# Hybrid transformer block: linear recurrence, windowed attention, feed-forward and embedding gate

A Trainium2 kernel in raw Bass, and a series of changes to it. Each change is traced through the code, then its result is given.

The kernel runs one block over 1024 tokens of width 1024, with hand-placed buffers and one instruction list for each engine. Weight pieces arrive as halves in four `stage` slots. The Scalar engine writes a high part to `w_hi`, Pool or the Vector engine subtracts it to get `w_lo`, and the Tensor engine multiplies in three passes. Attention runs over eight units of two 64-token chunks, with softmax shared by the Vector, Scalar and Pool engines while recurrence output groups are interleaved. The feed-forward part handles its first block directly and the later blocks with seven products each, adding results into `xT`. Counting semaphores such as `w_high`, `w_split`, `pt_done`, `sq_used` and `ffn_ready` order every hand-over.

## The inputs

The reference program's inputs, by name, type and shape:

~~~text
x: float32 [1, 1024, 1024]
p: float32 [1, 1, 1024, 256]
g_mix: float32 [1, 1024]
w_in: float32 [1, 1024, 1792]
w_conv: float32 [1, 4, 512]
b_conv: float32 [1, 512]
w_lru_a: float32 [1, 8, 64, 64]
b_lru_a: float32 [1, 512]
w_lru_i: float32 [1, 8, 64, 64]
b_lru_i: float32 [1, 512]
lru_lambda: float32 [1, 512]
sinks: float32 [1, 8]
g_lru_out: float32 [1, 512]
g_attn_out: float32 [1, 512]
w_out: float32 [1, 1024, 1024]
g_ffn: float32 [1, 1024]
w_ff1: float32 [1, 1024, 4096]
w_ff2: float32 [1, 4096, 1024]
g_ple: float32 [1, 1024]
w_ple_gate: float32 [1, 1024, 1024]
w_ple_proj: float32 [1, 256, 1024]
g_final: float32 [1024]
~~~

## The kernel

This version passes the check below. Parts that the changes do not touch are left out, as marked.

~~~python
from contextlib import ExitStack
import numpy as np
import concourse.bass as bass
from concourse import mybir
F32 = mybir.dt.float32
F32R = mybir.dt.float32r
ALU = mybir.AluOpType
ACT = mybir.ActivationFunctionType
AX = mybir.AxisListType
P = 128
SEQ = 1024
D = 1024
KD = D // P
HALF = SEQ // 2
LRU = D // 2
LT = LRU // P
ATT = D // 2
HD = 64
NQ, NKV = 8, 2
CHUNK = 64
KVW = NKV * HD
IN_W = 2 * LRU + ATT + 2 * KVW
FF = 4 * D
PLE = 256
EPS = 1e-6
NEG_INF = -1e30
UNITS = SEQ // (2 * CHUNK)
PAD = CHUNK
PIECE = 2048
HP = PIECE // 2
QP = HP // 2
STAGES = 4
IN_PIECES = IN_W // 256
OUT_PIECES = 4
FF_BLOCK = 256
FF_BLOCKS = FF // FF_BLOCK
GATE_PIECES = D // 256
PARTS = ((0, HALF), (HALF, HALF // 2), (HALF + HALF // 2, HALF // 2))
LAST = len(PARTS) - 1
FF_FIRST = IN_PIECES + OUT_PIECES
GATE_FIRST = FF_FIRST + 2
IN_GROUPS = 4 * IN_PIECES
L_GROUPS = 16
A_GROUPS = 16
L0 = IN_GROUPS
A0 = L0 + L_GROUPS
MAIN_GROUPS = A0 + A_GROUPS
IN_BANKS = 4
OUT_BANKS = 3
A_BANKS = (1, 2, 0, 3)
FIRST_FF = (1, 2, 0, 3)
GATE_AT = [5, 9, 13, 17]
H_MIX, H_LRU, H_ATT, H_PLE = 0, 16, 24, 32
SS_MIX, SS_LRU, SS_ATT, SS_FFN, SS_PLE, SS_FIN = 0, 2, 4, 6, 8, 10
SQ_TILES = [8, 8, 4, 4, 4, 4, 8, 8, 8, 8] + [12, 4, 4]
SQ_BY = [sum(SQ_TILES[:n + 1]) for n in range(len(SQ_TILES))]
RING = 2
GATE_TOKENS = (PARTS[0], (HALF, HALF), PARTS[1], PARTS[2])
CELLS = [(m, t) for t in (0, 1) for m in range(4)] + [(m, 0) for m in range(4, KD)] + [
    (m, t) for t in (2, 3) for m in range(4, KD)]
LATE_CELLS = [c for c in CELLS if c[1] > 0]
GATE_BANKS = (0, 1, 5, 6)
SP_STORES, ACT_STORES = (slice(0, 2), slice(4, 6)), (slice(2, 4), slice(6, 8))
POOL_OUT, DVE_OUT = (6, 7), range(6)
RING_FREE = 2
PRODUCTS = 7
VEC = {}
# ... lines 68 to 71 left out
NVEC = sum(v.stop - v.start for v in VEC.values())
def build(nc, x, p, vectors, gates_w, w_in, w_out, w_ff1, w_ff2, w_ple_gate, w_ple_proj, alibi, out):
    ctx = ExitStack()
    with ctx:
        KB = 1024
        base = -(-(nc.sbuf_base) // 32) * 32
        def at(name, offset, shape, dt=F32):
            return nc.alloc_sbuf_tensor_at(name, shape, dt, offset=base + offset)
        def sem(name):
            return ctx.enter_context(nc.semaphore(name))
        XT, HH, HL, WH, WL, ST = 0, 32 * KB, 64 * KB, 96 * KB, 112 * KB, 128 * KB
        T, Y, G, Q = 144 * KB, 160 * KB, 176 * KB, 192 * KB
        KV = 208 * KB
# ... lines 85 to 154 left out
        bank = [ctx.enter_context(nc.psum_tensor(f"bank{i}", [P, HALF], F32)) for i in range(8)]
# ... lines 156 to 192 left out
        def half(hf):
            return slice(hf * HALF, (hf + 1) * HALF)
        def w1_quarter(ring, q):
            return ring[:, FF_FIRST % 2, :].rearrange("p (k m c) -> p k m c", k=KD, m=2)[
                :, LT * (q // 2):LT * (q // 2 + 1), q % 2, :]
        def left(i, w, c):
            return (w1_quarter(w, 0), c[:, 1], c[:, 0], w1_quarter(w, 1), c[:, 2], w1_quarter(w, 2),
                    w1_quarter(w, 3))[i]
        def right(i, h, t):
            return (h[:, 0:LT, half(1)], t[2], t[1], t[3], h[:, LT:KD, half(0)], h[:, LT:KD, half(1)], t[4])[i]
        def unit_tile(u):
            return ring_tile(sq, SQ_BY[SS_ATT - 1] + u)
        def raw_h(k, hf):
            return raw[k // LT][hf][:, k % LT, :]
        def q_tile(j, hf):
            return qT[:, hf * 8:(hf + 1) * 8, j, :]
        def lx(j):
            return lane[:, j + 1, :]
        def yl(j):
            return lane[:, j, :]
        def v_win(c):
            return (v_first, v_second)[c // 8], c % 8
        def by_chunk(ap):
            return ap.rearrange("p (c q) -> p c q", q=CHUNK)
        def slot(n):
            return n % 2
# ... lines 219 to 230 left out
        def piece_free(eng, n):
            if n < IN_PIECES:
                eng.wait_ge(main_done, 4 * (n + 1))
            elif n < IN_PIECES + 2:
                eng.wait_ge(main_done, L0 + 8 * (n - IN_PIECES + 1))
            else:
                eng.wait_ge(main_done, A0 + 12 + 4 * (n - IN_PIECES - 2))
        def tokens(part):
            return slice(PARTS[part][0], sum(PARTS[part]))
        def span(n):
            return (half(n % 2), HALF) if n < SS_FIN else (tokens(n - SS_FIN), PARTS[n - SS_FIN][1])
        def ring_tile(ring, q):
            return ring[:, q % RING, :] if q < SQ_BY[SS_FIN] else ring[:, q % RING, 0:PARTS[LAST][1]]
        def result(k, part):
            return xT[:, k, tokens(part)]
        def cell(q):
            m, t = CELLS[q]
            first, width = GATE_TOKENS[t]
            return m, t, slice(first, first + width), width
# ... lines 250 to 254 left out
        def cell_square(q):
            return sq2[:, (SQ_BY[SS_FIN - 1] + q) % RING, 0:cell(q)[3]]
# ... lines 257 to 270 left out
        def _(sp):
            def load_x(i):
                hf, k = i // 4, 2 * (i % 4)
                sp.dma_start(xT[:, k:k + 2, half(hf)], x.rearrange("(k p) t -> p k t", p=P)[:, k:k + 2, half(hf)]
                             ).then_inc(x_in[i], 16)
            def load_half(s, src):
                if s >= STAGES:
                    sp.wait_ge(w_split, s - STAGES + 1)
                sp.dma_start(stage[:, s % STAGES, :], src).then_inc(stage_in[s % STAGES], 16)
            def load_piece(n, w, i):
                for h in range(2):
                    load_half(2 * n + h, w[i, h])
# ... lines 283 to 303 left out
            def load_w1(b):
                for h in range(2):
                    sp.dma_start(w_raw[:, FF_FIRST % 2, h * HP:(h + 1) * HP], w_ff1[b, h]).then_inc(w1_in, 16)
            def load_w2(b):
                sp.wait_ge(ff2_done, 16 * b)
                for h in range(2):
                    sp.dma_start(w_raw[:, (FF_FIRST + 1) % 2, h * HP:(h + 1) * HP], w_ff2[b, h]).then_inc(w2_in, 16)
            sp.wait_ge(ff1_done, 4)
            load_w1(1)
# ... lines 313 to 340 left out
        def _(pool):
# ... lines 342 to 345 left out
            pool.affine_select(out=ident[:, :], in_=ident[:, :], compare_op=ALU.not_equal, fill=1.0,
                               base=0, pattern=[[-1, P]], channel_multiplier=1).then_inc(consts, 1)
            def low(s):
                n = s // 2
                pool.wait_ge(w_high, s + 1)
                o = (s % 2) * HP
                lo, hi = w_lo[:, slot(n), o:o + HP], w_hi[:, slot(n), o:o + HP]
                pool.tensor_tensor(lo, stage[:, s % STAGES, :], hi, ALU.subtract).then_inc(w_split, 1)
            def sums(n, ring, total):
                for i in range(SQ_TILES[n]):
                    add_square(pool, n, i, ring, total)
            def probs(u):
                pool.wait_ge(den_done, u + 1)
                e = prob[:, u % 2, :].rearrange("p (b k) -> p b k", k=P)
                pool.tensor_tensor(e, e, den[:, u % 2, :].unsqueeze(2).to_broadcast([P, 8, P]),
                                   ALU.mult).then_inc(p_ready, 1)
            pool.wait_ge(w_split, 1)
            low(1)
            for i in range(2, KD):
                add_square(pool, SS_MIX + 1, i, sq, acc)
            low(2)
            low(3)
            pool.wait_ge(gw_high, 1)
            pool.tensor_tensor(gw_lo[:, :, :, :], gate_w[:, :, :, :], gw_hi[:, :, :, :], ALU.subtract
# ... lines 370 to 372 left out
                    pool.wait_ge(gates_done, 4 * j)
                for hf in range(2):
                    pool.wait_ge(gx_high, 2 * j + hf + 1)
                    pool.tensor_tensor(gx_lo[:, half(hf)], yl(j)[:, half(hf)], gx_hi[:, half(hf)], ALU.subtract
                                       ).then_inc(gx_low, 1)
            for n in range(2, IN_PIECES):
                low(2 * n)
                low(2 * n + 1)
                if n - 2 < LT:
                    gate_input_low(n - 2)
                if n == 5:
                    sums(SS_LRU, sq, acc)
                    sums(SS_LRU + 1, sq, acc)
            low(2 * 7)
            low(2 * 7 + 1)
            probs(0)
            probs(1)
            low(2 * 8)
            low(2 * 8 + 1)
            for u in range(2, UNITS):
                if u == 6:
                    low(2 * 9)
                    low(2 * 9 + 1)
                probs(u)
            low(2 * 10)
            low(2 * 10 + 1)
            sums(SS_FFN, sq, acc)
            def w1_low(b):
                done = 4 * b - 4
                a11, a21, a12, a22 = (w1_quarter(w_raw, q) for q in range(4))
                s1, s2, s4 = (s_raw[:, i] for i in range(3))
                pool.wait_ge(w1_in, 32 * b)
                pool.tensor_tensor(s1, a21, a22, ALU.add).then_inc(s_made, 1)
                pool.wait_ge(s_made, done + 1)
                pool.tensor_tensor(s2, s1, a11, ALU.subtract).then_inc(s_made, 1)
# ... lines 408 to 415 left out
            def w2_low(b):
                for h in range(2):
                    o = slice(h * HP, (h + 1) * HP)
                    pool.wait_ge(w2_high, 2 * b + (h - 1))
                    pool.tensor_tensor(w_lo[:, (FF_FIRST + 1) % 2, o], w_raw[:, (FF_FIRST + 1) % 2, o],
                                       w_hi[:, (FF_FIRST + 1) % 2, o], ALU.subtract).then_inc(w2_split, 1)
            low(2 * FF_FIRST + 3)
            pool.wait_ge(w_split, 2 * FF_FIRST + 4)
            w1_low(1)
            w2_low(1)
# ... lines 426 to 430 left out
            sums(SS_PLE, sq2, acc2)
            low(2 * GATE_FIRST)
            low(2 * GATE_FIRST + 1)
            low(2 * (GATE_FIRST + 1))
            low(2 * (GATE_FIRST + 1) + 1)
            sums(SS_PLE + 1, sq2, acc2)
            def final_add(q):
# ... lines 438 to 455 left out
        def _(pe):
            def passes(o, whi, wlo, hh, hl, first, last, onto=False):
                pe.matmul(o, whi, hh, start=first, stop=False, skip_group_check=onto)
                pe.matmul(o, whi, hl, start=False, stop=False, skip_group_check=onto)
                return pe.matmul(o, wlo, hh, start=False, stop=last, skip_group_check=onto)
# ... lines 461 to 494 left out
            def sum_rows(n, total, b):
                pe.wait_ge(sq_used, SQ_BY[n])
                if n >= 1:
                    pe.wait_ge(rms_done, n)
                tok, width = span(n)
                pe.matmul(bank[b][:, 0:width], ones[:, :], total[:, tok], start=True, stop=True
                          ).then_inc(ss_done, 1)
# ... lines 502 to 524 left out
            def scores(u):
                pe.wait_ge(main_free, IN_GROUPS - (0 if u >= UNITS // 2 else 2))
                if u >= 1:
                    pe.wait_ge(s_read, 2 * u)
# ... lines 529 to 540 left out
            def turn_p(u):
                pe.wait_ge(p_ready, u + 1)
                for g in range(NKV):
                    if u >= 1:
                        pe.wait_ge(pt0_read if g == 0 else pt1_read, u)
                    else:
                        pe.wait_ge(vt_read, 4)
                    for i in range(4):
                        last = pe.transpose(bank[6 + g][:, i * P:(i + 1) * P],
                                            prob[:, u % 2, (4 * g + i) * P:(4 * g + i + 1) * P], ident[:, :])
                    last.then_inc(pt_done, 1)
            def values(u):
                pe.wait_ge(pt0_read, u + 1)
                pe.wait_ge(pt1_read, u + 1)
                if u >= 1:
                    pe.wait_ge(o_read, u)
# ... lines 557 to 583 left out
            for u in range(UNITS):
                if u == UNITS - 2:
                    pe.wait_ge(s_read, 2 * UNITS)
                    sum_rows(SS_ATT, acc, 4)
                for i in range(2):
# ... lines 589 to 597 left out
            for g in range(A_GROUPS):
                hf, n, m = g // 8, (g % 8) // 4, g % 4
                if g == 3:
                    pe.wait_ge(o_read, UNITS)
                group(A0 + g, IN_PIECES + 2 + n, LT, m, hf, LT, H_ATT + 4 * hf if n == 0 and m == 0 else None,
                      hf == 0 and m == 0)
                if g == 1:
                    sum_rows(SS_ATT + 1, acc, 5)
                if g == 8:
                    sum_rows(SS_FFN, acc, 7)
            n1, n2 = FF_FIRST % 2, (FF_FIRST + 1) % 2
            def product(b, i):
                o = bank[(0, 1, 3, 2, 3, 0, 2)[i]][:, :]
# ... lines 611 to 619 left out
                for k in range(LT):
                    last = passes(o, whi[:, k, :], wlo[:, k, :], hh[:, k, :], hl[:, k, :], i < 4 and k == 0, k == LT - 1,
                                  i >= 4)
                last.then_inc(prod_done, 1)
# ... lines 624 to 636 left out
            pe.sem_inc(y_added, 4)
            pe.wait_ge(rms_done, SS_ATT + 2)
            pe.wait_ge(w_split, 2 * (FF_FIRST + 1))
            for hf in range(2):
                for m in range(2):
                    pe.wait_ge(relu_done, 2 * hf + m + 1)
                pe.wait_ge(main_free, A0 + (14, 16)[hf])
                for k, m in [(k, m) for k in range(KD) for m in range(2)]:
                    if m == 0:
                        pe.wait_ge(ffn_ready, KD * hf + k + 1)
                    c = k * 256 + m * P
                    last = passes(bank[FIRST_FF[2 * hf + m]][:, :], w_hi[:, n1, c:c + P], w_lo[:, n1, c:c + P],
                                  h_hi[:, k, half(hf)], h_lo[:, k, half(hf)], k == 0, k == KD - 1)
                    if k == KD - 1:
                        last.then_inc(ff1_done, 1)
                    if hf == 0 and m == 1 and k == 2:
                        sum_rows(SS_FFN + 1, acc, 7)
            pe.wait_ge(rms_done, SS_FFN + 2)
            pe.wait_ge(w_split, 2 * (FF_FIRST + 2))
            ff2(0)
            pe.wait_ge(relu_done, 4 + 4)
            for i in range(PRODUCTS):
                if i in (1, 2, 3, 6):
                    pe.wait_ge(t_ready[(0, 2, 1, 3, 0, 0, 4)[i]], LT)
                product(1, i)
            pe.wait_ge(w2_split, 2)
            ff2(1)
            with pe.Fori(2, FF_BLOCKS) as b:
                for i in range(PRODUCTS):
                    if i < 4:
                        pe.wait_ge((c11_read, u2_made, c12_made, c21_made)[i], b - 1)
# ... lines 668 to 674 left out
            def gate(q, middle=None):
# ... lines 676 to 682 left out
                for k in range(KD):
                    if m % 2 == 0 and k % 4 == 0:
                        pe.wait_ge(w_split, 2 * n + 1 + k // 4)
                    if m == 0:
                        pe.wait_ge(h_ready, H_PLE + KD * t + k + 1)
                    if middle is not None and k == 1:
                        middle()
                    c = k * 256 + (m % 2) * P
# ... lines 691 to 739 left out
        def _(act):
            def high(s):
                n = s // 2
                act.wait_ge(stage_in[s % STAGES], stage_count(s))
                o = (s % 2) * HP
                hi = w_hi[:, slot(n), o:o + HP]
                act.activation(hi, stage[:, s % STAGES, :], ACT.Copy).then_inc(w_high, 1)
            def stage_count(s):
                return 16 * (s // STAGES + 1)
            def split_high(i, src, scale, k, hf):
                dst = h_hi[:, k, half(hf)]
                if H_ATT <= i < H_PLE:
                    dst = by_chunk(dst)
                if scale is None:
                    act.activation(dst, src, ACT.Copy).then_inc(h_high, 1)
                else:
                    act.activation(dst, src, ACT.Copy, scale=scale).then_inc(h_high, 1)
            def square(q, ring, src):
                if q >= RING:
                    act.wait_ge(sq_used, q - RING + 1)
                act.activation(ring_tile(ring, q), src, ACT.Square).then_inc(sq_done, 1)
            def unit_square(u):
                act.wait_ge(o_read, u + 1)
                square(SQ_BY[SS_ATT - 1] + u, sq, qT[:, 2 * u:2 * u + 2, :, :].rearrange("p c j q -> p (c j q)"))
            def root(n, b, dst, width):
                act.wait_ge(ss_done, n + 1)
                tok, cols = span(n)
                act.activation(dst[:, tok], bank[b][:, 0:cols], ACT.Sqrt, bias=eps[:, 0:1],
                               scale=1.0 / width).then_inc(rms_done, 1)
            act.wait_ge(consts, 3)
            act.activation(lam[:, 2, :], ones[:, 0:LT], ACT.Square)
            act.wait_ge(first_w_in, 16)
            act.activation(w_hi[:, 0, 0:QP], stage[:, 0, 0:QP], ACT.Copy).then_inc(first_high, 1)
            act.wait_ge(vec_in, 16)
            act.wait_ge(first_x_in, 16)
            for hf in range(2):
                for k in range(KD):
# ... lines 777 to 780 left out
                    if hf == 0 and k == 0:
                        act.wait_ge(stage_in[0], 16)
                        act.activation(w_hi[:, 0, QP:HP], stage[:, 0, QP:HP], ACT.Copy).then_inc(w_high, 1)
                    if hf == 0 and k == 2:
                        high(1)
# ... lines 786 to 792 left out
            act.wait_ge(gatew_in, 16)
            act.activation(gw_hi[:, :, :, :], gate_w[:, :, :, :], ACT.Copy).then_inc(gw_high, 1)
            def gate_input_high(j):
                act.wait_ge(conv_done, j + 1)
                if j >= 1:
                    act.wait_ge(gates_done, 4 * j)
                for hf in range(2):
                    act.activation(gx_hi[:, half(hf)], yl(j)[:, half(hf)], ACT.Copy).then_inc(gx_high, 1)
            def lru_gates(j):
                if j >= 1:
# ... lines 803 to 813 left out
            for g in range(IN_GROUPS):
                if g % 4 == 0 and g >= 4:
                    n = g // 4 + 1
                    piece_free(act, n - 2)
# ... lines 818 to 836 left out
                if g in (22, 23):
                    root(SS_LRU + g - 22, 5, r_lru, LRU)
                if 21 <= g < 25:
                    i = g - 21
                    act.wait_ge(vt_done, i + 1)
                    act.wait_ge(state_done, LT)
                    v, c = v_win(4 * i)
                    act.activation(v[:, c:c + 4, :], bank[6 + i % 2][:, :].rearrange("p (c d) -> p c d", d=P), ACT.Copy
                                   ).then_inc(vt_read, 1)
            def exps(u):
                act.wait_ge(max_done, u + 1)
                for i in range(8):
                    e = prob[:, u % 2, i * P:(i + 1) * P]
                    act.activation(e, e, ACT.Exp, bias=nmax[:, u % 2, i:i + 1],
                                   accum_out=den[:, u % 2, i:i + 1]).then_inc(exp_done, 1)
                act.activation(esink[:, u % 2, :], smax[:, u % 2, :], ACT.Exp).then_inc(exp_done, 1)
            def lru_high(hf):
                act.wait_ge(main_done, IN_GROUPS - 2 + 2 * hf)
                for j in range(LT):
                    act.wait_ge(y_normed, 4 * hf + j + 1)
                    split_high(H_LRU + 4 * hf + j, yl(j)[:, half(hf)], None, j, hf)
            def att_high(hf):
                for j in range(LT):
                    act.wait_ge(att_normed, 4 * hf + j + 1)
                    split_high(H_ATT + 4 * hf + j, q_tile(j, hf), None, LT + j, hf)
            lru_high(0)
            exps(0)
            exps(1)
            lru_high(1)
            for u in range(UNITS):
                act.wait_ge(pt_done, 2 * u + 1)
                if u >= 1:
                    act.wait_ge(o_done, u)
                act.activation(probT[:, 0:512], bank[6][:, :], ACT.Copy).then_inc(pt0_read, 1)
                if u == 1:
                    piece_free(act, 6)
                    high(2 * 8)
                    high(2 * 8 + 1)
                if u == 4:
                    piece_free(act, 7)
                    high(2 * 9)
                    high(2 * 9 + 1)
                if u >= 1:
                    unit_square(u - 1)
                if u + 2 < UNITS:
                    exps(u + 2)
                if u == 6:
                    root(SS_ATT, 4, r_mix, ATT)
                if u == 7:
                    att_high(0)
            unit_square(UNITS - 1)
            piece_free(act, 8)
            high(2 * 10)
            high(2 * 10 + 1)
            root(SS_ATT + 1, 5, r_mix, ATT)
            def ffn_split(k, hf):
                act.wait_ge(ffn_normed, KD * hf + k + 1)
                act.activation(h_hi[:, k, half(hf)], raw_h(k, hf), ACT.Copy).then_inc(ffn_high, 1)
            def ffn_square(k, hf):
                act.wait_ge(main_free, A0 + 8 * hf + k + 1)
                square(SQ_BY[SS_FFN + hf] - 8 + k, sq, xT[:, k, half(hf)])
            for k in range(2):
                ffn_square(k, 0)
            att_high(1)
            for k in range(2, KD):
                ffn_square(k, 0)
            ffn_square(0, 1)
            root(SS_FFN, 7, r_ffn, D)
            ffn_square(1, 1)
            ffn_split(0, 0)
            ffn_split(1, 0)
            ffn_square(2, 1)
            ffn_split(2, 0)
            ffn_split(3, 0)
            piece_free(act, 9)
            high(2 * FF_FIRST)
            high(2 * FF_FIRST + 1)
            for k in (3, 4, 5):
                ffn_square(k, 1)
            ffn_split(4, 0)
            ffn_split(5, 0)
            for k in (6, 7):
                ffn_square(k, 1)
            ffn_split(6, 0)
            ffn_split(7, 0)
            piece_free(act, 10)
            high(2 * FF_FIRST + 2)
            root(SS_FFN + 1, 7, r_ffn, D)
            high(2 * FF_FIRST + 3)
            for k in range(KD):
                ffn_split(k, 1)
            def rectify(j):
                act.wait_ge(ff1_done, j + 1)
                if j >= 2:
                    act.wait_ge(u_ready, RING_FREE + j - 1)
                act.activation(relu[:, j % 2, :], bank[FIRST_FF[j]][:, :], ACT.Relu).then_inc(relu_done, 1)
                act.wait_ge(relu_done, 4 + j + 1)
                act.activation(u_hi[:, j % 2, half(j // 2)], relu[:, j % 2, :], ACT.Square).then_inc(u_high, 1)
                act.activation(usq[:, j % 2, :], relu[:, j % 2, :], ACT.Square).then_inc(u_sq, 1)
            rectify(0)
            rectify(1)
            def t_high_part(i):
                for k in range(LT):
                    act.wait_ge(t_made[i], k + 1)
                    if i == 2:
                        act.wait_ge(ffn_ready, KD + k + 1)
                    act.activation(t_hi[i][:, k, :], t_raw[i][:, k, :], ACT.Copy).then_inc(t_high[i], 1)
            def w1_high_part(b, i):
                if i in (1, 2, 3, 4):
                    act.wait_ge(s_made, 4 * b + ((0, 2, 1, 3, 4)[i] - 4))
                else:
                    act.wait_ge(w1_in, 32 * b)
                act.activation(left(i, w_hi, s_hi), left(i, w_raw, s_raw), ACT.Copy).then_inc(w1_high, 1)
            def hidden_high(b, i, src):
                act.wait_ge(u_sq, 4 * b + (RING_FREE + i + 1))
                act.activation(u_hi[:, (1, 0, 0, 1)[i], half((0, 0, 1, 1)[i])], src, ACT.Copy).then_inc(u_high, 1)
            def embedding_high():
                act.wait_ge(p_in, 16)
                for i in range(4):
                    act.activation(pT_hi[:, i % 2, half(i // 2)], pT[:, i % 2, half(i // 2)], ACT.Copy
                                   ).then_inc(pp_high, 1)
                act.wait_ge(pw_in, 32)
                for h in range(2):
                    o = slice(h * HP, (h + 1) * HP)
                    act.activation(pw_hi[:, o], pw_raw[:, o], ACT.Copy).then_inc(pw_high, 1)
            def ff_block(b, last=False):
                done = PRODUCTS * b - PRODUCTS
                act.wait_ge(prod_done, done + 1)
                act.wait_ge(u_ready, 4 * b + RING_FREE)
                act.activation(relu[:, 0, :], bank[0][:, :], ACT.Copy).then_inc(p1_read, 1)
                act.wait_ge(prod_done, done + 3)
                act.activation(relu[:, 1, :], bank[3][:, :], ACT.Copy).then_inc(p5_read, 1)
                act.wait_ge(w2_in, 32 * b)
                for h in range(2):
                    o = slice(h * HP, (h + 1) * HP)
                    act.activation(w_hi[:, (FF_FIRST + 1) % 2, o], w_raw[:, (FF_FIRST + 1) % 2, o], ACT.Copy
                                   ).then_inc(w2_high, 1)
                hidden_high(b, 0, relu[:, 1, :])
# ... lines 975 to 998 left out
            def ple_high(k, hf):
                act.wait_ge(y_added, 4 + 16 * (FF_BLOCKS - 1) + KD * hf + k + 1)
                split_high(H_PLE + KD * hf + k, xT[:, k, half(hf)], v_ple[:, k:k + 1], k, hf)
                square(SQ_BY[SS_PLE + hf] - 8 + k, sq2, xT[:, k, half(hf)])
            def keep(m):
                act.wait_ge(ple_done, m + 1)
                act.activation(kept[:, m, :], bank[m % 4][:, :], ACT.Copy).then_inc(pp_kept, 1)
            def gate_high(n):
                high(2 * n)
                high(2 * n + 1)
# ... lines 1009 to 1021 left out
            def sigmoid(q):
                act.wait_ge(gate_scaled, q + 1)
                g = gt[:, q % 2, 0:cell(q)[3]]
                act.activation(g, g, ACT.Sigmoid).then_inc(gate_sig, 1)
# ... lines 1026 to 1030 left out
            def final_scale(k):
                act.wait_ge(sq_done, SQ_BY[SS_FIN - 1] + CELLS.index((k, 1 if k < 4 else 3)) + 1)
                x_k = xT[:, k, tokens(LAST)]
                act.activation(scaled(k), x_k, ACT.Copy, scale=v_fin[:, k:k + 1]).then_inc(x_scaled, 1)
            for q in range(len(CELLS)):
                if q in (14, 17):
# ... lines 1037 to 1061 left out
        def _(dve):
# ... lines 1063 to 1067 left out
            def split_low(i, src, scale, k, hf):
                dve.wait_ge(h_high, i + 1)
                o, hi = h_lo[:, k, half(hf)], h_hi[:, k, half(hf)]
                if H_ATT <= i < H_PLE:
                    o, hi = by_chunk(o), by_chunk(hi)
                if scale is None:
                    dve.tensor_tensor(o, src, hi, ALU.subtract).then_inc(h_ready, 1)
                else:
                    dve.scalar_tensor_tensor(out=o, in0=src, scalar=scale, in1=hi, op0=ALU.mult,
                                             op1=ALU.subtract).then_inc(h_ready, 1)
            def w_low(s):
                n, o = s // 2, (s % 2) * HP
                dve.wait_ge(w_split, s)
                dve.wait_ge(w_high, s + 1)
                dve.tensor_tensor(w_lo[:, slot(n), o:o + HP], stage[:, s % STAGES, :], w_hi[:, slot(n), o:o + HP],
                                  ALU.subtract).then_inc(w_split, 1)
            def invert(n, dst):
                dve.wait_ge(rms_done, n + 1)
                link(dve.reciprocal(dst[:, span(n)[0]], dst[:, span(n)[0]]))
            def evac(g):
                n, hf, m = g // 4, (g % 4) // 2, g % 2
                dve.wait_ge(main_done, g + 1)
                if n < 2:
                    dst = lx(2 * n + m)[:, half(hf)]
                elif n < 4:
                    dst = gl[:, 2 * (n - 2) + m, half(hf)]
                elif n == 4:
                    dst = (kT, vT)[m][:, PAD + hf * HALF:PAD + (hf + 1) * HALF]
                else:
                    dst = q_tile(2 * (n - 5) + m, hf)
                src, r = main_bank(g)[0][:, :], r_mix[:, half(hf)]
                if n >= 5:
                    src, r = by_chunk(src), by_chunk(r)
                dve.tensor_tensor(dst, src, r, ALU.mult).then_inc(main_free, 1)
# ... lines 1102 to 1179 left out
            def norm_y(hf):
                for j in range(LT):
                    dve.wait_ge(sq_done, SQ_BY[SS_LRU + hf] - 3 + j)
                    dve.scalar_tensor_tensor(out=yl(j)[:, half(hf)], in0=yl(j)[:, half(hf)],
                                             scalar=v_lru[:, j:j + 1], in1=r_lru[:, half(hf)],
                                             op0=ALU.mult, op1=ALU.mult).then_inc(y_normed, 1)
            def low_y(hf):
                for j in range(LT):
                    dve.wait_ge(y_normed, 4 * hf + j + 1)
                    split_low(H_LRU + 4 * hf + j, yl(j)[:, half(hf)], None, j, hf)
            def softmax_front(u):
                if u >= 2:
                    dve.wait_ge(pt_done, 2 * (u - 1))
                s = prob[:, u % 2, :]
                for g in range(NKV):
                    dve.wait_ge(s_done, 2 * u + g + 1)
                    dve.scalar_tensor_tensor(
                        out=s[:, g * 512:(g + 1) * 512].rearrange("p (c k) -> p c k", c=2),
                        in0=bank[4 + g][:, :].rearrange("p (c k) -> p c k", c=2), scalar=HD ** -0.5,
                        in1=bias[:, g * 256:(g + 1) * 256].unsqueeze(1).to_broadcast([P, 2, 256]),
                        op0=ALU.mult, op1=ALU.add).then_inc(s_read, 1)
                dve.wait_ge(s_read, 2 * u + 2)
                blocks = s.rearrange("p (b k) -> p b k", k=P)
                if u == 0:
                    for g in range(NKV):
                        link(dve.memset(s[:, g * 512:g * 512 + 256].rearrange("p (a k) -> p a k", a=2)[:, :, 0:PAD],
                                        NEG_INF))
                nm, sm = nmax[:, u % 2, :], smax[:, u % 2, :]
                link(dve.tensor_reduce(nm, blocks, AX.X, ALU.max))
                link(dve.scalar_tensor_tensor(out=nm, in0=nm, scalar=-1.0, in1=nsink[:, :], op0=ALU.mult,
                                              op1=ALU.min))
                dve.tensor_tensor(sm, sink, nm, ALU.add).then_inc(max_done, 1)
            def softmax_sum(u):
                dve.wait_ge(exp_done, 9 * (u + 1))
                d = den[:, u % 2, :]
                link(dve.tensor_tensor(d, d, esink[:, u % 2, :], ALU.add))
                dve.reciprocal(d, d).then_inc(den_done, 1)
            def read_o(u):
                dve.wait_ge(o_done, u + 1)
                dve.tensor_copy(qT[:, 2 * u:2 * u + 2, :, :],
                                bank[3][:, :].rearrange("p (c j q) -> p c j q", c=2, q=CHUNK)).then_inc(o_read, 1)
            def add_l(g):
                n, hf, m = g // 8, (g % 8) // 4, g % 4
                dve.wait_ge(main_done, L0 + g + 1)
                dst = xT[:, 4 * n + m, half(hf)]
                dve.tensor_tensor(dst, main_bank(L0 + g)[0][:, :], dst, ALU.add).then_inc(main_free, 1)
            for g in range(4, IN_GROUPS - 2):
# ... lines 1227 to 1246 left out
                if g == 24:
                    norm_y(1)
            def unit_sum(u):
                q, c = SQ_BY[SS_ATT - 1] + u, 2 * CHUNK
                if u % 4 == 0:
                    dve.wait_ge(ss_done, SS_ATT - 1 + u // 4)
                dve.wait_ge(sq_done, q + 1)
                dve.wait_ge(sq_used, q)
                dve.tensor_reduce(by_chunk(acc[:, u * c:(u + 1) * c]),
                                  unit_tile(u).rearrange("p (c j q) -> p c q j", c=2, j=LT), AX.X, ALU.add
                                  ).then_inc(sq_used, 1)
            def att_norm(hf, tiles=range(LT)):
                for j in tiles:
                    dve.wait_ge(sq_done, SQ_BY[SS_ATT + hf])
                    dve.scalar_tensor_tensor(out=q_tile(j, hf), in0=q_tile(j, hf), scalar=v_att[:, j:j + 1],
                                             in1=by_chunk(r_mix[:, half(hf)]), op0=ALU.mult, op1=ALU.mult
                                             ).then_inc(att_normed, 1)
            def att_low(hf):
                for j in range(LT):
                    dve.wait_ge(att_normed, 4 * hf + j + 1)
                    split_low(H_ATT + 4 * hf + j, q_tile(j, hf), None, j + LT, hf)
            low_y(0)
            dve.wait_ge(bias_in, 16)
            dve.wait_ge(y_done, LT)
            softmax_front(0)
            softmax_front(1)
            softmax_sum(0)
            evac(IN_GROUPS - 2)
            evac(IN_GROUPS - 1)
            softmax_sum(1)
            low_y(1)
            for u in range(UNITS):
                if u >= 1:
                    read_o(u - 1)
                if 1 <= u < UNITS - 1:
                    softmax_sum(u + 1)
                add_l(2 * u)
                dve.wait_ge(pt_done, 2 * u + 2)
                if u >= 1:
                    dve.wait_ge(o_done, u)
                dve.tensor_copy(probT[:, 512:1024], bank[7][:, :]).then_inc(pt1_read, 1)
                if u + 2 < UNITS:
                    softmax_front(u + 2)
                if u == 6:
                    invert(SS_ATT, r_mix)
                if u == 7:
                    att_norm(0, (2, 3))
                    att_low(0)
                add_l(2 * u + 1)
                if 1 <= u < 6:
                    unit_sum(u - 1)
                if u == 6:
                    att_norm(0, (0, 1))
            read_o(UNITS - 1)
            for u in (5, 6, 7):
                unit_sum(u)
            def add_a(g):
                hf, k = g // 8, g % 8
                dve.wait_ge(main_done, A0 + g + 1)
                dst = xT[:, k, half(hf)]
                dve.tensor_tensor(dst, main_bank(A0 + g)[0][:, :], dst, ALU.add).then_inc(main_free, 1)
            def ffn_norm(k, hf):
                dve.scalar_tensor_tensor(out=raw_h(k, hf), in0=xT[:, k, half(hf)], scalar=v_ffn[:, k:k + 1],
                                         in1=r_ffn[:, half(hf)], op0=ALU.mult, op1=ALU.mult).then_inc(ffn_normed, 1)
            def ffn_low(k, hf):
                dve.wait_ge(ffn_high, KD * hf + k + 1)
                dve.tensor_tensor(h_lo[:, k, half(hf)], raw_h(k, hf), h_hi[:, k, half(hf)], ALU.subtract
                                  ).then_inc(ffn_ready, 1)
            def ffn_pair(k, hf):
                ffn_norm(k, hf)
                ffn_norm(k + 1, hf)
                ffn_low(k, hf)
                ffn_low(k + 1, hf)
            def ffn_sum(k):
                add_square(dve, SS_FFN + 1, k, sq, acc)
            add_a(0)
            add_a(1)
            invert(SS_ATT + 1, r_mix)
            att_norm(1)
            add_a(2)
            att_low(1)
            for g in range(3, 9):
                add_a(g)
            invert(SS_FFN, r_ffn)
            add_a(9)
            ffn_pair(0, 0)
            add_a(10)
            ffn_sum(0)
            ffn_pair(2, 0)
            add_a(11)
            ffn_sum(1)
            w_low(2 * FF_FIRST)
            w_low(2 * FF_FIRST + 1)
            for g in (12, 13):
                add_a(g)
                ffn_sum(g - 10)
            ffn_pair(4, 0)
            for g in (14, 15):
                add_a(g)
                ffn_sum(g - 10)
            ffn_sum(6)
            ffn_sum(7)
            ffn_pair(6, 0)
            w_low(2 * FF_FIRST + 2)
            invert(SS_FFN + 1, r_ffn)
            for k in range(0, KD, 2):
                ffn_pair(k, 1)
            dve.sem_inc(u_sq, RING_FREE)
            dve.sem_inc(u_ready, RING_FREE)
            dve.sem_inc(u_high, RING_FREE)
            def hidden_low(j):
                dve.wait_ge(u_sq, RING_FREE + j + 1)
                dve.wait_ge(u_high, RING_FREE + j + 1)
                dve.tensor_tensor(u_lo[:, j % 2, half(j // 2)], usq[:, j % 2, :], u_hi[:, j % 2, half(j // 2)],
                                  ALU.subtract).then_inc(u_ready, 1)
            def t_make(i, k):
                n11, n12, n21, n22 = (raw[0][1][:, k, :], raw[0][0][:, k, :], raw[1][1][:, k, :], raw[1][0][:, k, :])
                if i == 3:
                    dve.wait_ge(ff1_done, 2)
                    dve.wait_ge(ffn_normed, LT + k + 1)
                    ins = dve.tensor_tensor(t_raw[3][:, k, :], n22, n12, ALU.subtract)
                elif i == 1:
                    dve.wait_ge(ffn_ready, k + 1)
                    dve.wait_ge(ffn_normed, KD + k + 1)
                    ins = dve.tensor_tensor(t_raw[1][:, k, :], n12, n11, ALU.subtract)
                elif i == 2:
                    dve.wait_ge(ffn_ready, LT + k + 1)
                    dve.wait_ge(t_made[1], k + 1)
                    ins = dve.tensor_tensor(t_raw[2][:, k, :], n22, t_raw[1][:, k, :], ALU.subtract)
                else:
                    dve.wait_ge(ffn_ready, KD + LT + k + 1)
                    dve.wait_ge(t_made[2], k + 1)
                    ins = dve.tensor_tensor(t_raw[4][:, k, :], n21, t_raw[2][:, k, :], ALU.subtract)
                ins.then_inc(t_made[i], 1)
# ... lines 1381 to 1384 left out
            def square_up(c):
                return dve.scalar_tensor_tensor(out=c, in0=c, scalar=0.0, in1=c, op0=ALU.max, op1=ALU.mult
                                                ).then_inc(u_sq, 1)
# ... lines 1388 to 1392 left out
            def hidden(b):
# ... lines 1394 to 1413 left out
                dve.wait_ge(c11_read, b)
                square_up(c11)
                dve.wait_ge(prod_done, done + 7)
                dve.tensor_tensor(c21, bank[2][:, :], u2, ALU.add).then_inc(c21_made, 1)
                strassen_low(b, 2, c11)
                dve.wait_ge(c21_made, b)
                square_up(c21)
                strassen_low(b, 3, c21)
            def add_ff(b, q):
                hf, m = q // KD, q % KD
                dve.wait_ge(ff2_done, 16 * b + (q + 1))
                dst = xT[:, m, half(hf)]
                dve.tensor_tensor(dst, bank[4 + q % 4][:, :], dst, ALU.add).then_inc(y_added, 1)
            hidden_low(0)
            hidden_low(1)
            for i in (3, 1):
                for k in range(LT):
                    t_make(i, k)
            hidden_low(2)
            hidden_low(3)
            for q in range(16):
                k = q % LT
                if q < 4:
                    t_make(2, k)
                elif q < 8:
                    t_make(4, k)
                elif q < 12:
                    t_low(2, k)
                else:
                    t_low(1, k)
                add_ff(0, q)
            for k in range(LT):
                t_low(3, k)
            for k in range(LT):
                t_low(4, k)
            with dve.Fori(1, FF_BLOCKS - 1) as b:
                hidden(b)
                for q in range(16):
                    add_ff(b, q)
            hidden(FF_BLOCKS - 1)
            for q in range(16):
                add_ff(FF_BLOCKS - 1, q)
                if 2 <= q < 6:
                    k, hf = q % 2, q // 2 - 1
# ... lines 1458 to 1533 left out
def kernel(**inputs):
# ... lines 1535 to 1571 left out
    dist = np.abs(CHUNK + np.tile(np.arange(CHUNK), 2)[:, None] - np.arange(2 * CHUNK)[None, :])
# ... lines 1573 to 1575 left out
    args = {n: nc.dram_tensor(f"in_{n}", a.shape, mybir.dt.from_np(a.dtype), kind="ExternalInput").ap()
            for n, a in arrays.items()}
    out = nc.dram_tensor("out_x", (D, SEQ), F32, kind="ExternalOutput").ap()
# ... lines 1579 to 1582 left out
~~~

## The check

Each version is built for the chip and then run in the instruction-level simulator with its race detector on. The run must end, and the outputs must be finite and agree with the reference within bounds. A version can fail by a data race (a PSUM bank conflict among them), a semaphore race, a deadlock, NaN or inf, wrong values, a read of memory that it has not written, or a refusal by the build. The simulator fills memory that was never written with NaN and refuses most reads of bytes that still belong to an earlier tile.

## Change 1, to the kernel above

This one passes the check and is taken as given; some later changes start from it.

~~~diff
--- before.py
+++ after.py
@@ -649,7 +649,7 @@
                                   h_hi[:, k, half(hf)], h_lo[:, k, half(hf)], k == 0, k == KD - 1)
                     if k == KD - 1:
                         last.then_inc(ff1_done, 1)
-                    if hf == 0 and m == 1 and k == 2:
+                    if hf == 0 and m == 1 and k == 3:
                         sum_rows(SS_FFN + 1, acc, 7)
             pe.wait_ge(rms_done, SS_FFN + 2)
             pe.wait_ge(w_split, 2 * (FF_FIRST + 2))
@@ -855,19 +855,24 @@
                 for j in range(LT):
                     act.wait_ge(y_normed, 4 * hf + j + 1)
                     split_high(H_LRU + 4 * hf + j, yl(j)[:, half(hf)], None, j, hf)
-            def att_high(hf):
-                for j in range(LT):
+            def att_high(hf, tiles=range(LT)):
+                for j in tiles:
                     act.wait_ge(att_normed, 4 * hf + j + 1)
                     split_high(H_ATT + 4 * hf + j, q_tile(j, hf), None, LT + j, hf)
             lru_high(0)
             exps(0)
             exps(1)
-            lru_high(1)
             for u in range(UNITS):
                 act.wait_ge(pt_done, 2 * u + 1)
                 if u >= 1:
                     act.wait_ge(o_done, u)
                 act.activation(probT[:, 0:512], bank[6][:, :], ACT.Copy).then_inc(pt0_read, 1)
+                if u == 0:
+                    lru_high(1)
+                if u == UNITS - 1:
+                    act.wait_ge(pt_done, 2 * UNITS)
+                    act.activation(probT[:, 512:1024], bank[7][:, :], ACT.Copy).then_inc(pt1_read, 1)
+                    att_high(0, (0, 1))
                 if u == 1:
                     piece_free(act, 6)
                     high(2 * 8)
@@ -882,8 +887,8 @@
                     exps(u + 2)
                 if u == 6:
                     root(SS_ATT, 4, r_mix, ATT)
-                if u == 7:
-                    att_high(0)
+                if u == UNITS - 1:
+                    att_high(0, (2, 3))
             unit_square(UNITS - 1)
             piece_free(act, 8)
             high(2 * 10)
@@ -919,9 +924,9 @@
                 ffn_square(k, 1)
             ffn_split(6, 0)
             ffn_split(7, 0)
+            root(SS_FFN + 1, 7, r_ffn, D)
             piece_free(act, 10)
             high(2 * FF_FIRST + 2)
-            root(SS_FFN + 1, 7, r_ffn, D)
             high(2 * FF_FIRST + 3)
             for k in range(KD):
                 ffn_split(k, 1)
@@ -1261,8 +1266,8 @@
                     dve.scalar_tensor_tensor(out=q_tile(j, hf), in0=q_tile(j, hf), scalar=v_att[:, j:j + 1],
                                              in1=by_chunk(r_mix[:, half(hf)]), op0=ALU.mult, op1=ALU.mult
                                              ).then_inc(att_normed, 1)
-            def att_low(hf):
-                for j in range(LT):
+            def att_low(hf, tiles=range(LT)):
+                for j in tiles:
                     dve.wait_ge(att_normed, 4 * hf + j + 1)
                     split_low(H_ATT + 4 * hf + j, q_tile(j, hf), None, j + LT, hf)
             low_y(0)
@@ -1274,11 +1279,10 @@
             evac(IN_GROUPS - 2)
             evac(IN_GROUPS - 1)
             softmax_sum(1)
-            low_y(1)
-            for u in range(UNITS):
+            for u in range(UNITS - 1):
                 if u >= 1:
                     read_o(u - 1)
-                if 1 <= u < UNITS - 1:
+                if u >= 1:
                     softmax_sum(u + 1)
                 add_l(2 * u)
                 dve.wait_ge(pt_done, 2 * u + 2)
@@ -1287,19 +1291,25 @@
                 dve.tensor_copy(probT[:, 512:1024], bank[7][:, :]).then_inc(pt1_read, 1)
                 if u + 2 < UNITS:
                     softmax_front(u + 2)
-                if u == 6:
+                if u == 0:
+                    low_y(1)
+                if u == UNITS - 2:
+                    unit_sum(u - 1)
                     invert(SS_ATT, r_mix)
-                if u == 7:
-                    att_norm(0, (2, 3))
-                    att_low(0)
+                    att_norm(0, (0, 1))
                 add_l(2 * u + 1)
-                if 1 <= u < 6:
+                if 1 <= u < UNITS - 2:
                     unit_sum(u - 1)
-                if u == 6:
-                    att_norm(0, (0, 1))
+            read_o(UNITS - 2)
+            att_norm(0, (2,))
+            att_low(0, (0, 1))
+            att_norm(0, (3,))
+            att_low(0, (2, 3))
+            add_l(2 * UNITS - 2)
+            add_l(2 * UNITS - 1)
             read_o(UNITS - 1)
-            for u in (5, 6, 7):
-                unit_sum(u)
+            unit_sum(UNITS - 2)
+            unit_sum(UNITS - 1)
             def add_a(g):
                 hf, k = g // 8, g % 8
                 dve.wait_ge(main_done, A0 + g + 1)
@@ -1347,10 +1357,10 @@
             ffn_sum(6)
             ffn_sum(7)
             ffn_pair(6, 0)
-            w_low(2 * FF_FIRST + 2)
             invert(SS_FFN + 1, r_ffn)
             for k in range(0, KD, 2):
                 ffn_pair(k, 1)
+            w_low(2 * FF_FIRST + 2)
             dve.sem_inc(u_sq, RING_FREE)
             dve.sem_inc(u_ready, RING_FREE)
             dve.sem_inc(u_high, RING_FREE)
@@ -1426,15 +1436,21 @@
                 dve.tensor_tensor(dst, bank[4 + q % 4][:, :], dst, ALU.add).then_inc(y_added, 1)
             hidden_low(0)
             hidden_low(1)
-            for i in (3, 1):
-                for k in range(LT):
-                    t_make(i, k)
+            for k in range(LT):
+                t_make(3, k)
             hidden_low(2)
+            add_ff(0, 0)
+            t_make(1, 0)
+            t_make(1, 1)
             hidden_low(3)
-            for q in range(16):
+            add_ff(0, 1)
+            t_make(1, 2)
+            t_make(1, 3)
+            for q in range(2, 16):
                 k = q % LT
                 if q < 4:
-                    t_make(2, k)
+                    t_make(2, 2 * (q - 2))
+                    t_make(2, 2 * (q - 2) + 1)
                 elif q < 8:
                     t_make(4, k)
                 elif q < 12:
~~~

## Change 2, to the kernel above

~~~diff
--- before.py
+++ after.py
@@ -385,11 +385,10 @@
                     sums(SS_LRU + 1, sq, acc)
             low(2 * 7)
             low(2 * 7 + 1)
-            probs(0)
-            probs(1)
-            low(2 * 8)
-            low(2 * 8 + 1)
-            for u in range(2, UNITS):
+            for u in range(UNITS):
+                if u == 3:
+                    low(2 * 8)
+                    low(2 * 8 + 1)
                 if u == 6:
                     low(2 * 9)
                     low(2 * 9 + 1)
~~~

This change has the Pool engine subtract both halves of piece 8 just before `probs(3)` instead of just after `probs(1)`. Two things are to be checked: whether no wait on `w_high` or `den_done` closes a cycle between `low(2 * 8)` and `exps(3)`, and whether `w_split` still covers piece 8 before its matmuls and before each `stage` slot is reloaded.

Pool's `low(2 * 8)` waits for `w_high` 17, which `high(2 * 8)` supplies in the Scalar engine's iteration `u == 1`. That iteration needs `pt_done` 3, `o_done` 1 and, through `piece_free(act, 6)`, `main_done` 28. `probs(0)` and `probs(1)` stand above the new place. `probs(2)`, now ahead of it, waits for `den_done` 3. `softmax_sum(2)` provides that from `exps(2)`, issued in iteration `u == 0`. `exps(3)` follows `high(2 * 8 + 1)`, and `probs(3)` follows `low(2 * 8 + 1)`. Each wait leads back to an earlier unit, so there is no cycle.

Halves 14 and 15 leave `w_split` at 16. Halves 16 and 17 take it to 17 and 18, before half 18 at `u == 6`, so count `s + 1` still means half `s`. They occupy `stage` slots 0 and 1, whose next loads, 20 and 21, wait for 17 and 18. By `piece_free`, piece 8 serves output groups 8 to 15, and `add_l(8)` drains the first at `u == 4`. Pool reaches 18 without any of these groups.

Verdict: it passes the check.

Result: the version passed the check.

## Change 3, on top of change 1

~~~diff
--- before.py
+++ after.py
@@ -385,11 +385,10 @@
                     sums(SS_LRU + 1, sq, acc)
             low(2 * 7)
             low(2 * 7 + 1)
-            probs(0)
-            probs(1)
-            low(2 * 8)
-            low(2 * 8 + 1)
-            for u in range(2, UNITS):
+            for u in range(UNITS):
+                if u == 3:
+                    low(2 * 8)
+                    low(2 * 8 + 1)
                 if u == 6:
                     low(2 * 9)
                     low(2 * 9 + 1)
@@ -1449,8 +1448,8 @@
             for q in range(2, 16):
                 k = q % LT
                 if q < 4:
-                    t_make(2, 2 * (q - 2))
-                    t_make(2, 2 * (q - 2) + 1)
+                    t_make(2, k - 2)
+                    t_make(2, k)
                 elif q < 8:
                     t_make(4, k)
                 elif q < 12:
~~~

This change moves the Pool engine's `low(2 * 8)` and `low(2 * 8 + 1)` to just before `probs(3)` and makes the `t_make(2, ...)` tiles in the order 0, 2, 1, 3. Two things are to be checked: whether `w_split` still reaches piece 8's count before its waiters need it, and whether each count of `t_made[2]` vouches for the tile that its waiter reads.

`low(2 * 8)` waits for `w_high` 17, and `high(2 * 8)` runs in the Scalar iteration `u == 1`, which needs `pt_done` 3 and `o_done` 1. `probs(0)` to `probs(2)` stand ahead of it on Pool, and `exps(2)`, which feeds `probs(2)`, is issued at `u == 0`. Halves 16 and 17 therefore still bring `w_split` to 17 and 18, before half 18. The first place holds.

At `q` 2 and 3, `k` is 2 and 3, so `t_make(2, k - 2)` and `t_make(2, k)` produce tiles 0, 2, 1, 3. `t_made[2]` is 2 after tiles 0 and 2; tile 1 is the third increment. `t_make(4, 1)` waits with `dve.wait_ge(t_made[2], k + 1)` for 2, then reads `t_raw[2][:, 1, :]`. That count vouches for tile 2, not tile 1, so no semaphore orders the read after the write.

Four Vector operations separate the two. The Trainium skill's VectorE page reports that one intervening operation removed the stale read in the cases it measured, so on a chip this read is likely unharmed; the detector still asks for a semaphore. The Scalar engine's `t_high_part(2)` relies on the same count before it reads tile 1, and no queue order protects that read.

Verdict: it fails with a data race.

Result: the version failed with a data race.

~~~text
RaceCondition: Single-core race (core 0)
READ(raw10_79) without proper synchronization with prior op WRITE(raw10_79) which is DVE instruction #338, but this READ is only synchronized with DVE instructions through #336.
Prior Instruction I-5321 : DVE TensorTensor wait:S[t_made1]>=2 out=[dt.float32@raw10_79_set+512:[[2048, 128], [1, 512]]] in=[dt.float32@raw10_79_set+512:[[2048, 128], [1, 512]], dt.float32@raw00_77_set+512:[[2048, 128], [1, 512]]] op=AluOpType.subtract  update:S[t_made2]++1
Current Instruction I-5334 : DVE TensorTensor wait:S[t_made2]>=2 out=[dt.float32@raw11_80_set+512:[[2048, 128], [1, 512]]] in=[dt.float32@raw11_80_set+512:[[2048, 128], [1, 512]], dt.float32@raw10_79_set+512:[[2048, 128], [1, 512]]] op=AluOpType.subtract  update:S[t_made4]++1
~~~

## Change 4, on top of change 1

This one passes the check and is taken as given; a later change starts from it.

~~~diff
--- before.py
+++ after.py
@@ -385,11 +385,10 @@
                     sums(SS_LRU + 1, sq, acc)
             low(2 * 7)
             low(2 * 7 + 1)
-            probs(0)
-            probs(1)
-            low(2 * 8)
-            low(2 * 8 + 1)
-            for u in range(2, UNITS):
+            for u in range(UNITS):
+                if u == 3:
+                    low(2 * 8)
+                    low(2 * 8 + 1)
                 if u == 6:
                     low(2 * 9)
                     low(2 * 9 + 1)
@@ -649,7 +648,7 @@
                                   h_hi[:, k, half(hf)], h_lo[:, k, half(hf)], k == 0, k == KD - 1)
                     if k == KD - 1:
                         last.then_inc(ff1_done, 1)
-                    if hf == 0 and m == 1 and k == 3:
+                    if hf == 0 and m == 1 and k == 2:
                         sum_rows(SS_FFN + 1, acc, 7)
             pe.wait_ge(rms_done, SS_FFN + 2)
             pe.wait_ge(w_split, 2 * (FF_FIRST + 2))
~~~

## Change 5, on top of change 4

~~~diff
--- before.py
+++ after.py
@@ -648,7 +648,7 @@
                                   h_hi[:, k, half(hf)], h_lo[:, k, half(hf)], k == 0, k == KD - 1)
                     if k == KD - 1:
                         last.then_inc(ff1_done, 1)
-                    if hf == 0 and m == 1 and k == 2:
+                    if hf == 0 and m == 1 and k == 3:
                         sum_rows(SS_FFN + 1, acc, 7)
             pe.wait_ge(rms_done, SS_FFN + 2)
             pe.wait_ge(w_split, 2 * (FF_FIRST + 2))
@@ -1356,6 +1356,7 @@
             ffn_sum(6)
             ffn_sum(7)
             ffn_pair(6, 0)
+            w_low(2 * FF_FIRST + 2)
             invert(SS_FFN + 1, r_ffn)
             for k in range(0, KD, 2):
                 ffn_pair(k, 1)
~~~

This change returns `sum_rows(SS_FFN + 1, acc, 7)` to `k == 3` and inserts a `w_low(2 * FF_FIRST + 2)` call before `invert(SS_FFN + 1, r_ffn)`. Two things are to be checked: whether `sq_used` can reach its count while the Tensor engine waits at `k == 3`, and whether `w_split` rises exactly once per `stage` half, so that its waiters see only finished `w_lo` halves.

`sum_rows(SS_FFN + 1, acc, 7)` waits for `sq_used` 48. On the Vector queue `ffn_sum(7)` stands above `ffn_pair(6, 0)` and above the inserted call, and `ffn_pair(2, 0)` has already given the `ffn_ready` 4 that `k == 3` takes. The sum needs nothing issued after it, so the first place holds.

The version it starts from already calls `w_low(2 * FF_FIRST + 2)` after the last `ffn_pair(k, 1)`. Half 24 is now subtracted twice. Halves 22 and 23 bring `w_split` to 24, the inserted call to 25, and Pool's `low(2 * FF_FIRST + 3)` to 26, which satisfies `pool.wait_ge(w_split, 2 * FF_FIRST + 4)`. The later call waits only for `w_split` 24 and `w_high` 25, both long met, and raises the count to 27.

Nothing orders that increment after Pool's wait. If it lands before Pool's own, the two calls for half 24 make 26 without half 25. The count then no longer proves that half 25 of `w_lo` is written, for Pool or for the Tensor engine's wait on the same 26.

Verdict: it fails with a semaphore race.

Result: the version failed with a semaphore race.

~~~text
SemaphoreRace: DVE (I-5270) increments semaphore 142:w_split from 26 to 27 and is not ordered after Pool (I-434)'s wait for it >= 26, which can be met by Pool (I-432) (incremented it to 26) and also by this update: on hardware the wait may pass after either.
~~~

## Change 6, to the kernel above

~~~diff
--- before.py
+++ after.py
@@ -649,7 +649,7 @@
                                   h_hi[:, k, half(hf)], h_lo[:, k, half(hf)], k == 0, k == KD - 1)
                     if k == KD - 1:
                         last.then_inc(ff1_done, 1)
-                    if hf == 0 and m == 1 and k == 2:
+                    if hf == 0 and m == 1 and k == 3:
                         sum_rows(SS_FFN + 1, acc, 7)
             pe.wait_ge(rms_done, SS_FFN + 2)
             pe.wait_ge(w_split, 2 * (FF_FIRST + 2))
~~~

This change issues `sum_rows(SS_FFN + 1, acc, 7)` after the `k == 3` passes instead of the `k == 2` passes of the first feed-forward matmuls. Two things are to be checked: whether `ffn_ready` can reach the count for `k == 3` without needing `rms_done` from this sum, and whether the matmul into `bank[7]` leaves the open accumulation in `bank[FIRST_FF[1]]` intact.

The `k == 3` matmuls wait for `ffn_ready` 4, which `ffn_pair(2, 0)` completes on the Vector queue. Its `ffn_norm` uses the first half of `r_ffn`, inverted by `invert(SS_FFN, r_ffn)` on `rms_done` 7, and its `ffn_low` needs `ffn_high` 4 from `ffn_split(3, 0)`. Both come before the Scalar engine's `root(SS_FFN + 1, 7, r_ffn, D)`. `rms_done` 8, which depends on this sum, is awaited by `invert(SS_FFN + 1, r_ffn)`, after `ffn_sum(7)` and `ffn_pair(6, 0)`. `sq_used` 48 and `ffn_ready` 4 are thus both reached first, with no circle.

At that point `bank[FIRST_FF[0]]` and `bank[FIRST_FF[1]]`, banks 1 and 2, hold open sums. `sum_rows` writes `bank[7]` with `start=True`. The Trainium skill's PSUM page states that such a matmul clears written bits only in the 2 KiB bank of its output; 512 fp32 columns are exactly one bank. The `k == 4` passes therefore still accumulate. The earlier sum in `bank[7]` was read by `root(SS_FFN, 7, r_ffn, D)`, and `pe.wait_ge(rms_done, n)` with `n` 7 waits for that.

Verdict: it passes the check.

Result: the version passed the check.
